# A change to a kernel

A Trainium2 kernel in raw Bass. Each change is traced through the code before it is run; then its result is given, and at the end why.

## The inputs

From the reference program:

~~~python
D_MODEL = 1024
BATCH = 1
SEQ = 512
DEPTH = 2
D_MLSTM = D_MODEL
N_MLSTM_HEADS = 4
MLSTM_HEAD_DIM = D_MLSTM // N_MLSTM_HEADS
D_CONV = D_MODEL
N_CONV_GROUPS = 8
D_MIX = D_MLSTM + D_CONV
D_IN_PROJ = 2 * D_MLSTM + 2 * D_CONV
MLSTM_CONV_K = 4
CONFORMER_CONV_K = 31
CHUNK = 128
D_FF = 4 * D_MODEL
N_ADA = 6
EPS = 1e-6
DEPTH_2 = 1
HEAD_DIM = 64
A_HEADS = 8
A_KV_HEADS = 2
IDX_HEADS = 8
IDX_DIM = 64
TOPK_MAX = 256
B_HEADS = 8
B_KV_HEADS = 2
WINDOW = 128
Q_BLOCK = 128
D_FF_2 = 4 * D_MODEL
ROPE_THETA = 10000.0
RMS_EPS = 1e-6
LN_EPS = 1e-6
A_Q = A_HEADS * HEAD_DIM
A_KV = A_KV_HEADS * HEAD_DIM
IDX_Q = IDX_HEADS * IDX_DIM
B_Q = B_HEADS * HEAD_DIM
B_KV = B_KV_HEADS * HEAD_DIM
SPLIT_SIZES = (A_Q, A_KV, A_KV, IDX_Q, IDX_DIM, IDX_HEADS, B_Q, B_KV, B_KV, D_MODEL, D_MODEL)
D_IN = sum(SPLIT_SIZES)
_drawn_inputs = setup_inputs
def setup_inputs(seed=0):
    out = dict(first_inputs(seed))
    for name, value in second_inputs(seed + 1).items():
        if name != "x":
            out[name + "_2"] = value
    return out
def setup_inputs(seed=0):
    import zlib
    import numpy as np
    out = dict(_drawn_inputs(seed))
    spreads = {}
    factors = {'b_conv_m': 4.332,
     'g_mh': 3.299,
     'b_dw': 3.629,
     'b_cn': 6.398,
     'attn_norm_w_2': 5.682,
     'idx_k_norm_w_2': 8.0,
     'idx_k_norm_b_2': 8.0,
     'sinks_2': 33.28,
     'mlp_norm_w_2': 3.331,
     'final_norm_w_2': 8.011}
    for name, (base, spread) in spreads.items():
        noise = np.random.default_rng([zlib.crc32(name.encode()), seed]).standard_normal(out[name].shape)
        drawn = base * np.exp(spread * noise) if base else spread * noise
        out[name] = __import__('jax').numpy.asarray(drawn.astype(out[name].dtype))
    for name, factor in factors.items():
        out[name] = (out[name] * factor).astype(out[name].dtype)
    return out
~~~

## The kernel

This version passes the check below. Parts that the changes do not touch are left out, as marked.

~~~python
from contextlib import ExitStack
import numpy as np
import concourse.bass as bass
from concourse import mybir
ALU = mybir.AluOpType
ACT = mybir.ActivationFunctionType
F32 = mybir.dt.float32
F32R = mybir.dt.float32r
P = 128
T = 512
D = 1024
NT = D // P
LAYERS = 2
HEADS = 4
BLK = T // P
FF = 4
# ... lines 17 to 36 left out
O_GLU, O_XM, O_V, O_Q, O_K, O_VT, O_Z, O_HEAD, O_OUTH, O_FF = 0, 16, 24, 32, 40, 48, 56, 64, 80, 88
FF_TILES = 16
LAYER_TILES = O_FF + FF * FF_TILES
# ... lines 40 to 47 left out
class Signal:
    def __init__(self, sem, layer=0, group=0):
        self.sem, self.layer, self.group = sem, layer, group
# ... lines 51 to 62 left out
        self.eng, self.sem, self.n, self.loops, self.began = eng, sem, 0, [], []
# ... lines 64 to 67 left out
    def wait(self, n=None):
        v = self.n if n is None else n
        for register, per in self.loops:
            v = register * per + v
        self.eng.wait_ge(self.sem, v)
# ... lines 73 to 133 left out
def layer_plan():
# ... lines 135 to 151 left out
    for g in range(FF):
        plan.hidden_group(O_FF + g * FF_TILES)
    assert len(plan.used) == LAYER_CHUNKS + 1
    return plan
LAYER = layer_plan()
# ... lines 157 to 159 left out
SELECTED = float(np.float32(-3e38))
# ... lines 161 to 171 left out
PAIR_OF = {o + m: p for p, o in enumerate(FIRST_OF) for m in range(2 if p != 2 else 1)}
# ... lines 173 to 187 left out
def second_plan():
    plan = Plan(width={CHUNK_OF[2]: NT * IK})
    plan.quad(FIRST_OF[0])
    for p, o in enumerate(FIRST_OF):
# ... lines 192 to 206 left out
def program(nc, w, out):
    ctx = ExitStack()
    with ctx:
        def sb(name, shape, dt=F32):
            return ctx.enter_context(nc.sbuf_tensor(name, shape, dt))
        def ps(name):
            return ctx.enter_context(nc.psum_tensor(name, [P, T], F32))
        def sem(name):
            return ctx.enter_context(nc.semaphore(name))
# ... lines 216 to 223 left out
        sb("head_room", [P, HEAD_ROOM])
        slots_f, slots_r = [], []
        for k, (start, end) in enumerate(zip(starts, starts[1:])):
            with nc.sbuf_tensor(f"slot{k}_f", [P, end - start], F32) as slot_f:
                slots_f.append(slot_f)
            slots_r.append(sb(f"slot{k}_r", [P, end - start], F32R))
        region_f, region_r = Region(slots_f, starts), Region(slots_r, starts)
        def tile(slot, t, n=T):
            return region_f[:, slot + t * T:slot + t * T + n]
        def tile_r(slot, t):
            return region_r[:, slot + t * T:slot + (t + 1) * T]
        with nc.sbuf_tensor("ring_f", [P, RING, KC, CW], F32) as ring_f:
            pass
        ring_low = sb("ring_low", [P, RING, KC, CW], F32R)
        ring_high = sb("ring_high", [P, RING, KC, CW], F32R)
        X = sb("X", [P, NT, T])
        ident = sb("ident", [P, P])
        ones = sb("ones", [P, P])
# ... lines 242 to 247 stand in the diff
        floor_rows = sb("floor_rows", [P, P])
        sqt = sb("sqt", [P, 2, T])
        va = sb("va", [P, 2, T])
        mod = [sb(f"mod{l}", [P, 48]) for l in range(LAYERS)]
        ada_acc = sb("ada_acc", [P, T])
        scale = sb("scale", [P, 4 * NT])
        shift = sb("shift", [P, 2 * NT])
        cact = sb("cact", [P, NT])
        small = sb("small", [P, 64])
        ident_sums = sb("ident_sums", [P, 2 * HEADS])
        one_gain = sb("one_gain", [P, 2, 2, 2])
        zero = small[:, 0:1]
        bgate = small[0:8, 1:2]
        bgate_all = small[:, 1:2]
        eps_col = small[:, 2:3]
        one_col = small[:, 3:4]
        idle = small[:, 4:5]
# ... lines 265 to 269 left out
        PB = [ps(f"product{i}") for i in range(4)]
        PM = [ps(f"side{i}") for i in range(4)]
# ... lines 272 to 286 left out
        first_rows = [ada_acc[:], sqt[:, 0, :]]
# ... lines 288 to 294 left out
        one_row = ones[0:HEADS, 0:1].to_broadcast([HEADS, T])
# ... lines 296 to 298 left out
        tap = [sqt[:, 0, :], sqt[:, 1, :], va[:, 0, :], va[:, 1, :]]
# ... lines 300 to 314 left out
        LG = [sqt[:, 0, :], sqt[:, 1, :], va[:, 0, :], va[:, 1, :]]
# ... lines 316 to 337 left out
        done = Signal(sem("product_done"), LAYER.used[-1], 2 * FF_CHUNKS)
        head_done = Signal(sem("head_product_done"), 3 * HEADS)
        taken = [Signal(sem(f"product_taken{b}"), LAYER_TILES // 4, FF_TILES // 4) for b in range(4)]
        consts = Signal(sem("constants_ready"))
        x_loaded = Signal(sem("x_loaded"))
        c_loaded = Signal(sem("c_loaded"))
        first_loaded = [Signal(sem(f"first_ada_loaded{k}")) for k in range(ADA_GLU)]
        c_cols = Signal(sem("c_columns"))
        c_act = Signal(sem("c_activated"))
        xt_done = Signal(sem("x_transposed"))
        params_loaded = Signal(sem("params_loaded"), 16 * PARAM_DMAS)
        cols_done = Signal(sem("param_columns_done"), 1)
        ada_loaded = [Signal(sem(f"ada_loaded{b}"), 0, 16 * ADA_GROUP) for b in range(2)]
        ada_used = Signal(sem("ada_used"), 0, ADA_GROUP)
        ada_summed = Signal(sem("ada_summed"), 0, ADA_GROUP)
        ada_cols = Signal(sem("ada_columns"), 0, ADA_GROUP)
        y_sq = Signal(sem("output_squares"), 2 * NT)
# ... lines 355 to 360 stand in the diff
        y_rstd = Signal(sem("output_rstd"), 2)
        y_spread = Signal(sem("output_rstd_spread"), 2)
        x_summed = Signal(sem("residual_squares_summed"), 2)
        x_root = Signal(sem("residual_root"), 2)
        x_rstd = Signal(sem("residual_rstd"), 2)
        x_spread = Signal(sem("residual_rstd_spread"), 2)
        pair_sums = Signal(sem("head_square_sums"), HEADS)
        r_ready = Signal(sem("rstd_ready"))
        x_ready = Signal(sem("x_ready"), 16)
        hv_ready = Signal(sem("h_value_ready"), 16)
        hh_ready = Signal(sem("h_high_ready"), 16)
        hs_ready = Signal(sem("h_split_ready"), 16)
        xmh_ready = Signal(sem("xm_high_ready"), 8)
        c4_ready = Signal(sem("short_conv_ready"), 8)
        xc_ready = Signal(sem("xc_ready"), 8)
        xch_ready = Signal(sem("xc_high_ready"), 8)
        xcs_ready = Signal(sem("xc_split_ready"), 8)
# ... lines 378 to 429 left out
        cols_2 = Signal(sem("second_columns_done"))
# ... lines 431 to 474 left out
        def params_bank(layer):
            return PM[3] if layer else PB[0]
# ... lines 477 to 482 left out
        def spread_bank(t):
            return (PB[2], PB[3], PM[2], PM[3])[t % 4]
# ... lines 485 to 488 left out
        def out_square(b, t):
            return tile(SF if b else SH, t)
        def gained_square(b, t):
            return tile(SB_ if b else SC, t)
        def cross(b, k):
            return tile(SA if b else SD, k)
        def wait(eng, place, signal, n):
            eng.wait_ge(signal.sem, place.value(signal, n))
# ... lines 497 to 509 left out
        def bank(o):
            return PB[o % 4]
        block = ctx.enter_context(nc.Block())
        @block.sync
        def _(sp):
# ... lines 515 to 517 left out
            def load(plan, i, src, dst=None):
# ... lines 519 to 521 left out
                sp.dma_start(slot if dst is None else dst(slot), src).then_inc(loaded[chunk_slot(i)].sem, 16)
# ... lines 523 to 540 left out
            def load_group(plan, i0, first, second, g, after=lambda c: None):
                load_quad(plan, i0, lambda r, c: first(r, c), 0, (g * D, g * D + CW))
                after(3)
                for p in range(2, 4):
                    load_pair(plan, i0 + 2 * p, lambda r, c: first(r, c), 0, g * D + p * CW)
# ... lines 546 to 562 left out
            def load_params(l):
# ... lines 564 to 566 left out
                def param(dst, src):
                    sp.dma_start(dst, src).then_inc(params_loaded.sem, 16)
# ... lines 569 to 576 left out
            for l in range(LAYERS):
# ... lines 578 to 608 left out
                for c, (r0, r1) in enumerate(((0, 2048), (2048, 3072))):
# ... lines 610 to 651 left out
            for r, name in enumerate(("attn_norm_w_2", "mlp_norm_w_2")):
# ... lines 653 to 658 left out
            for p, (col, n) in enumerate(PROJ):
# ... lines 660 to 670 left out
            for c, (b, p) in enumerate(BRANCHES):
# ... lines 672 to 687 left out
        def _(pool):
            pool.memset(ones[:], 1.0).then_inc(pool_sem, 1)
            pool.memset(ident[:], 0.0).then_inc(pool_sem, 1)
# ... lines 691 to 699 left out
            pool.affine_select(out=ident[:], in_=ident[:], compare_op=ALU.not_equal, fill=1.0, base=0,
# ... lines 701 to 718 left out
            def sum_outputs(place, b, t):
# ... lines 720 to 723 left out
                pool.tensor_tensor(out_square(b, 0), out_square(b, 0), out_square(b, t), ALU.add).then_inc(y_sums.sem, 1)
# ... lines 725 to 727 left out
                pool.tensor_tensor(gained_square(b, 0), gained_square(b, 0), gained_square(b, t),
# ... lines 729 to 816 left out
        def _(act):
            steps = Steps(act, act_sem)
            def high_part(place, plan, i):
# ... lines 820 to 824 left out
                act.activation(whole(ring_high[:, s, :, :], n), whole(ring_f[:, s, :, :], n),
                               ACT.Copy).then_inc(high_ready.sem, 1)
            class Ahead:
                def __init__(self, plan, made, first=0):
                    self.plan, self.made, self.first = plan, made, first
                def upto(self, place, n):
                    while self.made < self.first + n:
                        high_part(place, self.plan, self.made)
                        self.made += 1
                def of(self, place, i, last=None):
                    upto = i + AHEAD + 1
                    if last is not None:
                        upto = min(upto, last)
                    self.upto(place, upto - self.first)
            def square_root_next():
                steps.did(act.activation(idle, zero, ACT.Sqrt))
                steps.wait()
            def deviation(place, sums, n, signal, at=0):
                act.activation(root[:, at:at + sums.shape[1]], sums, ACT.Sqrt, bias=eps_col,
                               scale=1.0 / n).then_inc(signal.sem, 1)
            def output_stats(place, b, slot, gain, ready, weights):
                for t in range(NT):
                    if t < CHAINED - 1:
                        weights(t)
                    ready(t)
                    act.activation(out_square(b, t), tile(slot, t), ACT.Square).then_inc(y_sq.sem, 1)
                    if t < CHAINED:
# ... lines 852 to 857 stand in the diff
                weights(NT - 1)
                wait(act, place, x_summed, b + 1)
                deviation(place, x_sums, D, x_root, BLK)
            def split_high(place, n, ahead, move=None, value=lambda t: va[:, t % 2, :], begin=None):
                for t in range(NT):
                    if begin is not None and t == BLK:
                        begin()
                    if t == (0 if begin is None else BLK):
                        ahead.upto(place, AHEAD + 1)
                    wait(act, place, hv_ready, 8 * n + t + 1)
                    if move is not None:
                        ins = act.activation(tile_r(SA, t), value(t), ACT.Identity, bias=move(t))
                    else:
                        ins = act.activation(tile_r(SA, t), value(t), ACT.Copy)
                    ins.then_inc(hh_ready.sem, 1)
                ahead.upto(place, EARLY)
            def mlp_group(place, plan, ahead, i0, o0, stats=None, last=None):
                for t in range(NT):
                    ahead.of(place, i0 + t, last)
                    wait_done(act, place, plan, o0 + t)
                    if t >= 2:
                        wait_taken(act, place, o0 + t - 2)
                    act.activation(sqt[:, t % 2, :], bank(o0 + t)[:], ACT.Relu).then_inc(relu_ready.sem, 1)
                    if t:
                        hidden_high(place, o0, t - 1)
                hidden_high(place, o0, NT - 1)
                if stats is None:
                    ahead.of(place, i0 + FF_CHUNKS - 1 + EARLY - AHEAD, last)
                else:
                    def weights(t):
                        ahead.of(place, i0 + NT + t, last)
                    stats(lambda t: wait_taken(act, place, o0 + NT + t), weights)
            def hidden_high(place, o0, t):
                wait_taken(act, place, o0 + t)
                act.activation(tile_r(SC, t), va[:, t % 2, :], ACT.Copy).then_inc(fh_ready.sem, 1)
            def conv_high(place, t):
                wait(act, place, ca_ready, t + 1)
                act.activation(tile_r(SD, t), tile(SC, t), ACT.Copy).then_inc(cah_ready.sem, 1)
            class Taps:
                def __init__(self):
                    self.made = 0
                def first(self, place):
# ... lines 900 to 916 left out
            for s in range(BLK):
                ins = act.activation(region_f[:, SF + s * D:SF + (s + 1) * D], x_rows[:, s, :], ACT.Square,
                                     accum_out=x_sums[:, s:s + 1])
# ... lines 920 to 922 left out
            def first_rows_out(k):
# ... lines 924 to 926 left out
                act.activation(first_rows[k % 2], PM[0 if k % 2 == 0 else 3][:], ACT.Copy).then_inc(ada_summed.sem, 1)
            for l in range(LAYERS):
# ... lines 929 to 943 left out
                for p in range(4):
                    for t in (2 * p, 2 * p + 1):
                        ahead.of(place, I_GLU + 4 * p + t % 2)
                        if t == 4:
                            taps.first(place)
# ... lines 949 to 965 left out
                for t in range(NT):
# ... lines 967 to 971 left out
                    steps.did(act.activation(xm(t, CONV_M - 1, T), bank(o)[:], ACT.Copy))
                    steps.wait()
                    act.activation(tile_r(SG, t), bank(o)[:], ACT.Copy).then_inc(xmh_ready.sem, 1)
# ... lines 975 to 978 left out
                for hd in range(HEADS):
                    taps.make(place, 1)
                    for t in (2 * hd, 2 * hd + 1):
# ... lines 982 to 987 left out
                        act.activation(xm(t, CONV_M - 1, T), bank(o)[:], ACT.Copy).then_inc(taken[o % 4].sem, 1)
                    for t in (2 * hd, 2 * hd + 1):
                        wait(act, place, xc_ready, t + 1)
                        act.activation(tile_r(SG, t), tile(SF, t), ACT.Copy).then_inc(xch_ready.sem, 1)
                for t in range(NT):
# ... lines 993 to 995 left out
                    act.activation(tile(SH, t), bank(o)[:], ACT.Copy).then_inc(taken[o % 4].sem, 1)
                    if t % 2:
                        taps.make(place, 1)
                for hd in range(HEADS):
                    ahead.of(place, I_K + hd // 2)
                    wait_done(act, place, LAYER, O_K + 2 * hd + 1)
                    for t in (2 * hd, 2 * hd + 1):
                        o = O_K + t
                        act.activation(tile(SG, t), bank(o)[:], ACT.Copy).then_inc(taken[o % 4].sem, 1)
                    taps.make(place, 2)
                for j in range(8):
# ... lines 1007 to 1010 left out
                    for half, signal in ((0, vhalf_ready), (1, taken[o % 4])):
                        hd = 2 * (j % 2) + half
                        at = j // 2 * HEADS + hd
                        act.activation(vtok[:, j // 2, hd * 2 * P:(hd + 1) * 2 * P], bank(o)[:, half * 2 * P:(half + 1) * 2 * P],
                                       ACT.Copy, accum_out=v_sums[:, at:at + 1]).then_inc(signal.sem, 1)
# ... lines 1016 to 1028 left out
                for t in range(NT):
# ... lines 1030 to 1032 left out
                    if t == 2:
                        wait(act, place, acol_done, 1)
                        act.activation(a_cols, PM[1][:, 0:BLK * HEADS], ACT.Copy).then_inc(acol_ready.sem, 1)
# ... lines 1036 to 1054 left out
                def conv_share(t):
                    o = o_outa(t)
                    wait_done(act, place, LAYER, o)
                    act.activation(tile(SA, t), bank(o)[:], ACT.Copy).then_inc(taken[o % 4].sem, 1)
# ... lines 1059 to 1102 left out
                def head_out_high(t):
                    wait(act, place, hy_ready, t + 1)
                    act.activation(tile_r(SF, t), va[:, t % 2, :], ACT.Copy).then_inc(hyh_ready.sem, 1)
# ... lines 1106 to 1114 left out
                with act.Fori(0, FF - 1) as g:
                    steps.enter(g, 0)
                    mlp_group(Place(l, g), LAYER, Ahead(LAYER, I_FF + EARLY), I_FF, O_FF)
                    steps.leave(FF - 1)
                mlp_group(Place(l, FF - 1), LAYER, Ahead(LAYER, I_FF + EARLY), I_FF, O_FF,
# ... lines 1120 to 1123 left out
            def swap(src, dst, signal, quadrants=4):
                for q in range(quadrants):
                    p0, p1 = q * 32, (q ^ 1) * 32
                    act.activation(dst[p0:p0 + 32, :], src[p1:p1 + 32, :], ACT.Copy).then_inc(signal.sem, 1)
            def rope(r):
# ... lines 1129 to 1134 left out
                swap(bank(o), sqt[:, r % 2, :], swapped)
# ... lines 1136 to 1138 left out
            act.activation(ik_raw, bank(U_IK)[0:IK, :], ACT.Copy).then_inc(taken[U_IK % 4].sem, 1)
# ... lines 1140 to 1152 left out
            def token_values(k, o):
                ahead.of(place, CHUNK_OF[PAIR_OF[o]])
                wait_done(act, place, SECOND, o)
                act.activation(relu_s[k], bank(o)[:], ACT.Copy).then_inc(taken[o % 4].sem, 1)
            def values_out(k):
                act.wait_ge(vt_done.sem, k + 1)
                act.activation(VT[k], PM[3][:], ACT.Copy).then_inc(vt_ready.sem, 1)
# ... lines 1160 to 1187 left out
            def scores_out(u):
# ... lines 1189 to 1192 left out
                act.activation(PT[u % 4][:, 0:n], PM[2 + u % 2][:, 0:n], ACT.Copy).then_inc(pt_ready[0].sem, 1)
            def exponents(u):
# ... lines 1195 to 1199 left out
                act.activation(LG[u % 4][:, 0:n], LG[u % 4][:, 0:n], ACT.Exp, bias=neg_max(u), scale=-1.0,
                               accum_out=exp_sum(u)).then_inc(exp_ready.sem, 1)
# ... lines 1202 to 1206 left out
            def output_out(wd):
# ... lines 1208 to 1210 left out
                if wd < 4:
                    act.activation(ot_part(region_r, B_HIGH, wd), src, ACT.Copy).then_inc(ot_high.sem, 1)
                else:
                    act.activation(ot_part(region_f, OUT_A, wd), src, ACT.Copy).then_inc(taken[o % 4].sem, 1)
            def gate_out(t):
                o = u_gate(t)
                wait_done(act, place, SECOND, o)
                act.activation(tile(SF, t), bank(o)[:], ACT.Copy).then_inc(taken[o % 4].sem, 1)
# ... lines 1219 to 1243 left out
            for t in range(4):
                act.activation(tile_r(SA, t), region_f[:, OUT_A + t * T:OUT_A + (t + 1) * T],
                               ACT.Copy).then_inc(ot_rounded.sem, 1)
# ... lines 1247 to 1249 left out
            for t in range(NT):
# ... lines 1251 to 1256 left out
                act.activation(tile_r(SH, t), va[:, t % 2, :], ACT.Copy).then_inc(mix_high.sem, 1)
            def rows_out(t):
                wait(act, place, xt_done, NT + t + 1)
                act.activation(XT[:, :, t * P:(t + 1) * P], PM[t % 4][:].rearrange("p (s c) -> p s c", s=BLK),
                               ACT.Copy).then_inc(x_ready.sem, 1)
            square_root_next()
            for t in range(NT):
# ... lines 1264 to 1266 left out
                act.activation(tile_r(SA, t), X[:, t, :], ACT.Identity, scale=gain).then_inc(hh_ready.sem, 1)
# ... lines 1268 to 1274 left out
            def square_sums(k, s, part, signal):
                at = s % 2 * D // 2 if part.shape[1] < D else 0
                return act.activation(squares_2[:, at:at + part.shape[1]], part, ACT.Square,
                                      accum_out=square_cols(k)[:, s:s + 1]).then_inc(signal.sem, 1)
            with act.Fori(0, FF - 1) as g:
                steps.enter(g, 0)
                mlp_group(Place(LAYERS, g), SECOND, Ahead(SECOND, J_FF + EARLY), J_FF, U_FF)
# ... lines 1282 to 1297 left out
            mlp_group(Place(LAYERS, FF - 1), SECOND, Ahead(SECOND, J_FF + EARLY), J_FF, U_FF, last_rows, J_FF + FF_CHUNKS)
        @block.vector
        def _(dve):
            steps = Steps(dve, dve_sem)
            pending = []
            def ada_take():
                while pending:
                    place, k, dst = pending.pop()
                    wait(dve, place, ada_cols, k + 1)
                    settled(dve)
                    if k < ADA_UNITS:
                        steps.did(dve.tensor_copy(dst, PM[1][:, 0:4]))
                    else:
                        steps.did(dve.tensor_reduce(dst, PM[1][:].rearrange("p (c k) -> p c k", c=4),
                                                    mybir.AxisListType.X, ALU.add))
            def ada_unit(place, k, dst, slot=SG):
# ... lines 1314 to 1338 left out
                pending.append((place, k, dst))
# ... lines 1340 to 1353 left out
            def normalise(place, gain, move, last_gains):
                wait(dve, place, r_ready, 1)
                def value(t):
                    if t >= 2:
                        wait(dve, place, hs_ready, t - 1)
                    dve.scalar_tensor_tensor(va[:, t % 2, :], X[:, t, :], gain(t), rb,
# ... lines 1360 to 1372 left out
            def residual_product(place, b, slot, gain, t):
                k = t if t >= CHAINED else min(t, 1)
                ins = dve.scalar_tensor_tensor(cross(b, k), PM[2][:], gain(t), tile(slot, t), ALU.mult, ALU.mult)
                if t >= CHAINED:
                    ins.then_inc(cross_ready.sem, 1)
                    return
                steps.did(ins)
                if t == 0:
                    return
                steps.wait()
                ins = dve.tensor_tensor(cross(b, 0), cross(b, 0), cross(b, 1), ALU.add)
                if t < CHAINED - 1:
                    steps.did(ins)
                else:
                    ins.then_inc(cross_ready.sem, 1)
            def residual_beside(place, b, t):
                if t > CHAINED:
                    wait(dve, place, cross_ready, 3 * b + t - CHAINED + 1)
# ... lines 1391 to 1396 stand in the diff
                steps.did(dve.tensor_tensor(one_gain[:, b, :, 1], g, g, ALU.mult))
            def boundary(place, b, slot, n, gain, gain_next, move):
                sums, beside = PM[3], PB[2]
                v, q, u = (beside[:, k * BLK:(k + 1) * BLK] for k in range(3))
                by_kind = sums[:, 0:2 * BLK].rearrange("p (s k) -> p k s", k=2)
                r_out, r_x, w = inv_cols[:, 0:BLK], inv_cols[:, BLK:2 * BLK], root[:, 2 * BLK:3 * BLK]
                x0 = 8 * (b + 1)
                def scaled(t):
                    steps.did(dve.tensor_tensor(passing(t), tile(slot, t), rb_out, ALU.mult))
                def moved(t):
                    dve.scalar_tensor_tensor(X[:, t, :], passing(t), gain(t), X[:, t, :], ALU.mult,
                                             ALU.add).then_inc(x_ready.sem, 1)
                def value(t):
                    wait(dve, place, x_ready, x0 + t + 1)
                    dve.scalar_tensor_tensor(passing(t), X[:, t, :], gain_next(t), rb,
                                             ALU.mult, ALU.mult).then_inc(hv_ready.sem, 1)
                def low(t):
# ... lines 1414 to 1429 left out
                steps.did(dve.scalar_tensor_tensor(u, PB[1][:, 0:BLK], 2.0, w, ALU.mult, ALU.add))
# ... lines 1431 to 1454 left out
            def hidden(place, o0, k0, amid=None):
# ... lines 1456 to 1459 left out
                for t in range(NT):
# ... lines 1461 to 1463 left out
                    dve.scalar_tensor_tensor(va[:, t % 2, :], bank(o0 + t)[:], 0.0, sqt[:, t % 2, :],
# ... lines 1465 to 1470 left out
            def mlp_group(place, plan, o0, k0, between=None, first=None, final=None, amid=None):
                hidden(place, o0, k0, amid)
                wait(dve, Place(place.layer), y_cleared, 1)
                settled(dve)
                for t in range(NT):
                    if between is not None and t % 2 == 0:
                        between(t // 2)
                    o = o0 + NT + t
                    if first is not None:
                        first(t)
                    wait_done(dve, place, plan, o)
                    dve.tensor_tensor(tile(SE, t), bank(o)[:], tile(SE, t), ALU.add).then_inc(taken[o % 4].sem, 1)
                    if final is not None:
                        wait_taken(dve, place, o)
                        final(t)
            def conv_pair(place, t0, taps, weight, src, dst, bias, signal, counted, begin=0, end=None, beside={}):
                end = taps if end is None else end
                steps.wait()
                for k in range(begin, end):
                    if k in beside:
                        beside[k]()
                    for t in (t0, t0 + 1):
                        wk = cols[:, weight + k * NT + t:weight + k * NT + t + 1]
                        running = PM[2 + t % 2][:]
                        sum_in = tile(dst, t) if k == begin else running
                        sum_out = tile(dst, t) if k == end - 1 else running
# ... lines 1497 to 1515 left out
            steps.did(dve.tensor_scalar(neg_ident, ident[0:HEADS, 0:HEADS], -1.0, None, ALU.mult))
            steps.did(dve.tensor_tensor(gate_pick, ident[:, 0:8], ident[:, 40:48], ALU.add))
            for at in (80, 120):
                steps.wait()
                steps.did(dve.tensor_tensor(gate_pick, gate_pick, ident[:, at:at + 8], ALU.add))
            steps.did(dve.tensor_tensor(row_pick[:], ident[:, 0:8], ident[:, 32:40], ALU.add))
            for at in (64, 96):
                steps.wait()
                steps.did(dve.tensor_tensor(row_pick[:], row_pick[:], ident[:, at:at + 8], ALU.add))
# ... lines 1525 to 1532 left out
            for t in range(NT):
                wait(dve, Place(), xt_done, t + 1)
                dve.tensor_copy(X[:, t, :], PB[t % 4][:]).then_inc(x_ready.sem, 1)
# ... lines 1536 to 1539 left out
            for l in range(LAYERS):
# ... lines 1541 to 1553 left out
                def gate_gain(dst, m, g):
                    steps.did(dve.tensor_tensor(scale[:, dst * NT:(dst + 1) * NT], md[:, m * NT:(m + 1) * NT],
# ... lines 1556 to 1762 left out
                    dve.tensor_tensor(tile_r(SG, t), va[:, t % 2, :], tile_r(SF, t).bitcast(F32),
                                      ALU.subtract).then_inc(hys_ready.sem, 1)
                for t in range(NT):
                    if t >= 2:
                        wait(dve, place, hys_ready, t - 1)
                    dve.tensor_tensor(va[:, t % 2, :], tile(SG, t), PM[t // 2][:], ALU.mult).then_inc(hy_ready.sem, 1)
                    if t:
                        head_low(t - 1)
                head_low(NT - 1)
                for t in range(NT):
                    o = O_OUTH + t
                    if t % 2 == 0 and ADA_GLU + t // 2 < ADA_UNITS:
                        modulation(ADA_GLU + t // 2, SB_)
                    residual_beside(place, 0, t)
                    if l == 0 and t == 6:
                        ada_take()
                        add_bias(24, 40)
# ... lines 1780 to 1785 stand in the diff
                    wait_taken(dve, place, o)
                    residual_product(place, 0, SA, lambda u: scale[:, NT + u:NT + u + 1], t)
                boundary(place, 0, SA, 1, lambda t: scale[:, NT + t:NT + t + 1],
                         lambda t: scale[:, 2 * NT + t:2 * NT + t + 1], lambda t: shift[:, NT + t:NT + t + 1])
                with dve.Fori(0, FF - 1) as g:
                    per_group = DVE_GROUP if l == 0 else 0
                    steps.enter(g, per_group)
                    inner = Place(l, g)
                    def between(n):
                        ada_unit(inner, ADA_UNITS + n, mod[1][:, bass.ds(g * (4 * ADA_GROUP) + 4 * n, 4)])
                    mlp_group(inner, LAYER, O_FF, 0, between if l == 0 else None)
                    ada_take()
                    steps.leave(FF - 1)
                inner = Place(l, FF - 1)
                def late_unit(n):
                    if l == 0:
                        ada_unit(inner, ADA_UNITS + n, md[:, 4 * LATE_UNITS[n]:4 * LATE_UNITS[n] + 4])
                def last_between(n):
                    if l == 0 and n == 0:
                        ada_take()
# ... lines 1806 to 1813 stand in the diff
                    dve.wait_ge(cols_2.sem, 1)
                    steps.did(dve.tensor_copy(cols[:, 0:2 * NT], PM[0][:, 0:2 * NT]))
                    steps.did(dve.tensor_scalar(neg_sink, PM[0][:, 2 * NT:3 * NT], -1.0, None, ALU.mult))
                    steps.wait()
                    boundary(place, 1, SE, 0, lambda t: scale[:, 3 * NT + t:3 * NT + t + 1],
                             lambda t: cols[:, t:t + 1], None)
                else:
                    boundary(place, 1, SE, 0, lambda t: scale[:, 3 * NT + t:3 * NT + t + 1],
                             lambda t: scale[:, t:t + 1], lambda t: shift[:, t:t + 1])
            place = Place(LAYERS)
            wait(dve, place, hs_ready, NT)
            def rope(r, dst):
                o = ROPED[r]
                v, s = va[:, r % 2, :], sqt[:, r % 2, :]
                dve.wait_ge(swapped.sem, 4 * (r + 1))
                if r >= 2:
                    dve.wait_ge(roped.sem, ROPE_SUMS[r - 2])
                dve.tensor_tensor(v, bank(o)[:], C4, ALU.mult).then_inc(taken[o % 4].sem, 1)
# ... lines 1832 to 1834 left out
                for to, p0, p1 in dst:
# ... lines 1836 to 1906 left out
            def logits(u):
# ... lines 1908 to 1910 left out
                if wd < 4:
                    mask = mask_own if qb == 0 else mask_pair
                    first = neg_sink[:, h:h + 1]
                else:
                    mask = mask_own if qb == 0 else AM[qb][:, 0:n]
                    first = -SELECTED
# ... lines 1917 to 1919 left out
                if wd < 4:
                    dve.tensor_copy(LG[u % 4][:, n:n + 1], first).then_inc(sink_ready.sem, 1)
                dve.tensor_tensor_reduce(LG[u % 4][:, 0:n], PM[u % 2][:, 0:n], mask, -1.0 / 8, first,
# ... lines 1923 to 1984 left out
            for t in range(NT):
                o = U_OUT + t
                wait_done(dve, place, SECOND, o)
                dve.tensor_tensor(X[:, t, :], bank(o)[:], X[:, t, :], ALU.add).then_inc(taken[o % 4].sem, 1)
                wait_taken(dve, place, o)
                wait(dve, place, hh_ready, NT + t + 1)
                dve.scalar_tensor_tensor(tile_r(SB_, t), X[:, t, :], cols[:, NT + t:NT + t + 1],
# ... lines 1992 to 2009 left out
            with dve.Fori(0, FF - 1) as g:
                steps.enter(g, 0)
                inner = Place(LAYERS, g)
                hidden(inner, U_FF, 0)
                for n in range(2 * BLK):
                    add_rows(inner, n, lambda o, s: wait_done(dve, inner, SECOND, o))
                steps.leave(FF - 1)
            inner = Place(LAYERS, FF - 1)
            hidden(inner, U_FF, 0)
            for n in range(BLK):
                add_rows(inner, n, lambda o, s: wait_done(dve, inner, SECOND, o))
            dve.wait_ge(rope_loaded.sem, 16 * 9)
            for s in range(BLK):
                wait_taken(dve, inner, U_FF + NT + s)
# ... lines 2024 to 2027 left out
            for n in range(BLK, 2 * BLK):
                add_rows(inner, n, lambda o, s: dve.wait_ge(rows_done.sem, s + 1))
# ... lines 2030 to 2040 left out
        def _(pe):
# ... lines 2042 to 2045 left out
            def use_chunk(place, plan, i, jobs, need=None, width=P, amid=None):
                wait(pe, place, low_ready, plan.split(i))
                s = chunk_slot(i)
                for at, (o, parts, start, stop) in enumerate(jobs):
# ... lines 2050 to 2053 left out
                    for n, (kk, c, (hs, ls), k) in enumerate(parts):
# ... lines 2055 to 2087 left out
            def token_sums(sums, squares, start, stop):
                for s in range(BLK):
                    ins = pe.matmul(sums[:, s:s + 1], squares[:, s * P:(s + 1) * P], ones[:, 0:1],
                                    start=start and s == 0, stop=stop and s == BLK - 1)
                return ins
            def spread(dst, columns):
                for s in range(BLK):
                    ins = pe.transpose(dst[:, s * P:(s + 1) * P], columns[:, s:s + 1].to_broadcast([P, P]), ident[:])
                return ins
            def quarter_sums(dst, q, r, squares, start, stop):
                return pe.matmul(dst[32 * q:32 * q + 32, 0:P], one_hot[:, 7 - r:39 - r], squares, start=start, stop=stop)
            def quarter_spread(dst, q, r):
                rows_q = slice(32 * q, 32 * q + 32)
                return pe.matmul(dst, row_pick[rows_q, r:r + 1].to_broadcast([32, P]), inv_cols[rows_q, :],
                                 start=True, stop=True)
            def keep_busy(side, n):
                for _ in range(n):
                    pe.matmul(side[:], ident[:], ones[:, 0:1].to_broadcast([P, T]), start=True, stop=True)
            def narrow(dst, at, step, src, moving, start=False, stop=False):
                n = moving.shape[1]
                for s in range(BLK):
                    c = at + step * s
# ... lines 2110 to 2122 stand in the diff
                    ins = narrow(PM[3], 0, 2, out_square(b, t), one_gain[:, b, t - CHAINED, :], stop=last)
                    if last:
                        ins.then_inc(y_summed.sem, 1)
                    wait(pe, place, cross_ready, 3 * b + t - CHAINED + 2)
                    ins = narrow(PB[1], 0, 1, cross(b, t), ones[:, 0:1], stop=last)
                ins.then_inc(cross_summed.sem, 1)
                wait(pe, place, y_rstd, b + 1)
                spread(PM[1], inv_cols[:, 0:BLK]).then_inc(y_spread.sem, 1)
                keep_busy(PB[0], 1)
                wait(pe, place, x_rstd, b + 1)
                spread(PM[2], inv_cols[:, BLK:2 * BLK]).then_inc(x_spread.sem, 1)
                keep_busy(PB[0], 3)
            def params_columns(place, l):
                wait(pe, place, params_loaded, 16 * PARAM_DMAS)
                settled(pe)
                for r, n in ((0, V_BCN + NT), (1, P), (2, P), (3, (CONV_C - 28) * NT)):
                    ins = pe.transpose(params_bank(l)[:, r * P:r * P + n], rows[l][0:n, r, :], ident[0:n, 0:n])
# ... lines 2140 to 2154 left out
            def ada_columns(place, k):
                wait(pe, place, ada_summed, k + 2)
                for c in range(4):
                    part = ada_acc[:, c * P:(c + 1) * P]
                    if k < ADA_UNITS:
                        ins = pe.matmul(PM[1][:, c:c + 1], part, ones[:, 0:1], start=True, stop=True)
                    else:
                        ins = pe.transpose(PM[1][:, c * P:(c + 1) * P], part, ident[:])
                ins.then_inc(ada_cols.sem, 1)
            def mlp_group(place, plan, i0, o0, k0, between=None, amid=None, early=lambda p: None):
                h = Need(lambda k: wait(pe, place, hs_ready, 8 + k + 1))
                use_quad(place, plan, i0, o0, (SA, SB_), h)
                early(1)
                for p in range(2, 4):
                    use_pair(place, plan, i0 + 2 * p, o0 + 2 * p, (SA, SB_), h)
                    early(p)
                f = Need(lambda k: wait(pe, place, fs_ready, k0 + k + 1))
                for p in range(4):
                    use_pair(place, plan, i0 + 8 + 2 * p, o0 + NT + 2 * p, (SC, SD), f, amid if p == 3 else None)
                    if between is not None:
                        between(p)
            pe.wait_ge(consts.sem, 1)
            pe.wait_ge(c_loaded.sem, 16)
            pe.transpose(PM[0][:, 0:NT], c_rows, ident[0:NT, 0:NT]).then_inc(c_cols.sem, 1)
            for t in range(NT):
# ... lines 2180 to 2183 left out
                for s in range(BLK):
                    ins = pe.transpose(PB[t % 4][:, s * P:(s + 1) * P], x_rows[:, s, t * P:(t + 1) * P], ident[:])
                ins.then_inc(xt_done.sem, 1)
            for l in range(LAYERS):
# ... lines 2188 to 2230 left out
                def value_transposes(j):
# ... lines 2232 to 2235 left out
                    for q in range(4):
                        ins = pe.transpose(bank(O_VT + j)[:, q * P:(q + 1) * P],
                                           xm(4 * (j % 2) + q, CONV_M - 1 + j // 2 * P, P), ident[:])
                    ins.then_inc(vtr_done.sem, 1)
                moved = 0
                for i, kinds in ((I_GATE, (0, 1)), (I_GATE + 1, (2,))):
                    wait_loaded(pe, place, i)
                    weights = gate_weights(ring_f[:, chunk_slot(i), :, :], 2 * len(kinds))
                    for a, kind in enumerate(kinds):
# ... lines 2245 to 2262 left out
                def conv_mean(t):
# ... lines 2264 to 2271 left out
                    pe.matmul(PM[t % 2][:], ones[:], tile(SC, t), start=True, stop=True).then_inc(cmean.sem, 1)
# ... lines 2273 to 2289 left out
                for s in range(BLK):
                    ins = pe.transpose(PM[1][:, s * HEADS:(s + 1) * HEADS], a_row[:, s * P:(s + 1) * P],
                                       ident[0:HEADS, 0:HEADS])
# ... lines 2293 to 2418 left out
                for p in range(4):
                    use_half(place, LAYER, I_OUT + 8 + 2 * p, O_OUTH + 2 * p, (SF, SG), 0, y)
                    if l == 0 and p:
                        ada_columns(place, ADA_GLU + p - 1)
                    use_half(place, LAYER, I_OUT + 8 + 2 * p, O_OUTH + 2 * p, (SF, SG), 1, y,
                             (lambda: chained_sums(place, 0)) if p == 3 else None)
                    if l == 0 and p == 1:
                        params_columns(Place(1), 1)
                boundary(place, 0)
                def between_in(inner):
                    def between(p):
                        ada_columns(inner, ADA_UNITS + p)
                    return between if l == 0 else None
                with pe.Fori(0, FF - 1) as g:
                    mlp_group(Place(l, g), LAYER, I_FF, O_FF, 0, between_in(Place(l, g)))
                inner = Place(l, FF - 1)
                def late_columns(p):
                    if l == 0 and p in (1, 3):
# ... lines 2437 to 2442 stand in the diff
                boundary(place, 1)
            place = Place(LAYERS)
            need = Need(lambda k: wait(pe, place, hs_ready, k + 1))
            def values(k):
                o = (U_AV, U_BV)[k]
                wait_taken(pe, place, o)
                if k:
                    pe.wait_ge(vt_ready.sem, k)
                for s in range(BLK):
                    ins = pe.transpose(PM[3][:, s * P:(s + 1) * P], relu_s[k][:, s * P:(s + 1) * P], ident[:])
                ins.then_inc(vt_done.sem, 1)
            def index_scores(u):
                qb, h = u // IH + 1, u % IH
                b = h % 2 * HD
                if u == 0:
                    pe.wait_ge(ik_ready.sem, 2)
                if u >= 2:
                    pe.wait_ge(score_relu.sem, u - 1)
# ... lines 2461 to 2467 left out
            for p, (col, n) in enumerate(PROJ[:P_GATE]):
# ... lines 2469 to 2490 left out
                if p == 3:
                    wait_taken(pe, place, U_IK)
                    for s in range(BLK):
                        ins = pe.transpose(PM[0][:, s * IH:(s + 1) * IH], ik_raw[HD:IK, s * P:(s + 1) * P],
                                           ident[HD:IK, HD:IK])
                    ins.then_inc(ik_sums.sem, 1)
                    pe.matmul(PM[1][0:HD, :], ones[0:HD, 0:HD], ik_raw[0:HD, :], start=True, stop=True).then_inc(ik_sums.sem, 1)
                if p == 4:
                    pe.wait_ge(ik_squared.sem, 1)
                    pe.matmul(PM[2][0:HD, :], ones[0:HD, 0:HD], ik_tmp, start=True, stop=True).then_inc(ik_sums.sem, 1)
# ... lines 2501 to 2519 left out
            def transposes(u):
# ... lines 2521 to 2525 left out
                for s in range(unit_keys(u) // P):
                    ins = pe.transpose(PM[2 + u % 2][:, s * P:(s + 1) * P], LG[u % 4][:, s * P:(s + 1) * P], ident[:])
# ... lines 2528 to 2545 left out
            def side_job(n, parts=range(KC)):
                if n < GATE_JOBS:
                    wd, kh, m = n // 4, n // 2 % 2, n % 2
                    o, i = u_gate(2 * wd + m), CHUNK_OF[P_GATE + wd] + kh
                    first, last, need_of = kh == 0, kh == 1, lambda kk: None
                    operands = [(tile_r(SA, KC * kh + kk), tile_r(SB_, KC * kh + kk)) for kk in range(KC)]
                else:
# ... lines 2553 to 2555 left out
                    first, last, need_of = True, True, lambda kk: None if b else split_a(kk)
# ... lines 2557 to 2560 left out
                for kk in parts:
                    if kk == 0:
                        wait(pe, place, low_ready, SECOND.split(i))
                        if first:
                            wait_bank(pe, place, o)
                    need_of(kk)
                    ins = product(bank(o)[:], ring_high[:, s, kk, m * P:(m + 1) * P], ring_low[:, s, kk, m * P:(m + 1) * P],
                                  *operands[kk], first and kk == 0, last and kk == KC - 1)
# ... lines 2569 to 2591 left out
            def token_rows(*tiles):
                for t in tiles:
# ... lines 2594 to 2596 left out
                    for s in range(BLK):
                        ins = pe.transpose(PM[t % 4][:, s * P:(s + 1) * P], X[:, t, s * P:(s + 1) * P], ident[:])
# ... lines 2599 to 2650 left out
~~~

## The check

Each version is built for the chip and then run in the instruction-level simulator with its race detector on. The run must end, and the outputs must be finite and agree with the reference within bounds. A version can fail by a data race, a semaphore race, a deadlock, NaN or inf, wrong values, a read of memory that it has not written, or a refusal by the build. The simulator fills memory that was never written with NaN and refuses most reads of bytes that still belong to an earlier tile. The race detector takes semaphore waits and drains, with what follows from them, as order. Queue order serves between TensorE's matmuls and transposes, except in the row-tile case below; on another engine it does not order a compute instruction's write after an earlier compute instruction's read, whatever the distance. It also counts as data races, when nothing orders them, two engines on one PSUM bank and 32-partition quadrant, reads included; two matmuls from different row tiles of one tiling mode into one bank and quadrant; and two Pool instructions in which different Q7 cores both read or both write the same 16 partitions, the cores being counted from each operand's start partition. A wait on an engine's compute instruction covers its earlier compute instructions. Most reads of SBUF or PSUM bytes last written under another tensor's name are refused, padding included.

## Change 1, to the kernel above

~~~diff
--- before.py
+++ after.py
@@ -242,6 +242,7 @@
         upper = sb("upper", [P, P])
         param_cols = [sb(f"cols{l}", [P, T]) for l in range(LAYERS)]
         root = sb("root", [P, P])
+        chain_cols = sb("chain_cols", [P, 3 * BLK])
         inv_cols = sb("inv_cols", [P, P])
         one_hot = sb("one_hot", [P, 39])
         row_pick = sb("row_pick", [P, 8])
@@ -355,6 +356,8 @@
         yg_sq = Signal(sem("gained_squares"), 2 * CHAINED)
         y_sums = Signal(sem("output_square_sums"), 4 * (CHAINED - 1))
         cross_ready = Signal(sem("residual_products"), 2 * 3)
+        turned = Signal(sem("chained_squares_turned"), 2 * 3)
+        chain_ready = Signal(sem("chained_columns_ready"), 2 * 3)
         y_summed = Signal(sem("output_summed"), 2)
         cross_summed = Signal(sem("residual_products_summed"), 2)
         y_root = Signal(sem("output_root"), 2)
@@ -852,6 +855,12 @@
                         act.activation(gained_square(b, t), tile(slot, t), ACT.Square, scale=gain(t)).then_inc(yg_sq.sem, 1)
                     if CHAINED - 1 <= t < NT - 1:
                         weights(t)
+                    if t == NT - 2:
+                        wait(act, place, turned, 3 * b + 1)
+                        for s in range(BLK):
+                            ins = act.activation(sqt[:, 0, s * P:(s + 1) * P], PB[1][:, s * P:(s + 1) * P], ACT.Copy,
+                                                 accum_out=chain_cols[:, 2 * BLK + s:2 * BLK + s + 1])
+                        ins.then_inc(chain_ready.sem, 1)
                 square_root_next()
                 wait(act, place, y_summed, b + 1)
                 deviation(place, y_totals, D, y_root)
@@ -1391,6 +1400,12 @@
                 elif t:
                     steps.wait()
                 steps.did(dve.tensor_copy(PM[2][:], X[:, t, :]))
+            def chained_columns(place, b):
+                for k, bank_k in enumerate((PB[0], PM[0])):
+                    wait(dve, place, turned, 3 * b + 2 + k)
+                    by_token = chain_cols[:, 0:2 * BLK].rearrange("p (s k) -> p k s", k=2)[:, k, :]
+                    dve.tensor_reduce(by_token, bank_k[:].rearrange("p (s c) -> p s c", s=BLK), mybir.AxisListType.X,
+                                      ALU.add).then_inc(chain_ready.sem, 1)
             def gain_columns(b, dst):
                 steps.wait()
                 g = scale[:, dst * NT + CHAINED:(dst + 1) * NT]
@@ -1780,6 +1795,8 @@
                         pre_hidden()
                     if l == 0 and t == 4:
                         take_params(Place(1))
+                    if t == NT - 1:
+                        chained_columns(place, 0)
                     wait_taken(dve, place, o_outa(t))
                     wait_done(dve, place, LAYER, o)
                     dve.tensor_tensor(tile(SA, t), bank(o)[:], tile(SA, t), ALU.add).then_inc(taken[o % 4].sem, 1)
@@ -1806,8 +1823,12 @@
                         add_bias(40, 48)
                         post_hidden()
                         pre_mixer(mod[1], param_cols[1])
+                def before_last(t):
+                    residual_beside(place, 1, t)
+                    if t == NT - 1:
+                        chained_columns(place, 1)
                 late_unit(0)
-                mlp_group(inner, LAYER, O_FF, 0, last_between, first=lambda t: residual_beside(place, 1, t),
+                mlp_group(inner, LAYER, O_FF, 0, last_between, first=before_last,
                           amid=lambda: late_unit(1),
                           final=lambda t: residual_product(place, 1, SE, lambda u: scale[:, 3 * NT + u:3 * NT + u + 1], t))
                 if l == LAYERS - 1:
@@ -2110,13 +2131,20 @@
                     ins = pe.matmul(dst[:, c:c + n], src[:, s * P:(s + 1) * P], moving, start=start and s == 0,
                                     stop=stop and s == BLK - 1)
                 return ins
+            def turn_sums(dst, squares):
+                for s in range(BLK):
+                    ins = pe.transpose(dst[:, s * P:(s + 1) * P], squares[:, s * P:(s + 1) * P], ident[:])
+                ins.then_inc(turned.sem, 1)
             def chained_sums(place, b):
+                wait(pe, place, cross_ready, 3 * b + 1)
+                turn_sums(PB[1], cross(b, 0))
                 wait(pe, place, y_sums, 2 * (CHAINED - 1) * (b + 1))
-                narrow(PM[3], 0, 2, out_square(b, 0), ones[:, 0:1], start=True)
-                narrow(PM[3], 1, 2, gained_square(b, 0), ones[:, 0:1])
-                wait(pe, place, cross_ready, 3 * b + 1)
-                narrow(PB[1], 0, 1, cross(b, 0), ones[:, 0:1], start=True)
+                turn_sums(PB[0], out_square(b, 0))
+                turn_sums(PM[0], gained_square(b, 0))
             def boundary(place, b):
+                wait(pe, place, chain_ready, 3 * (b + 1))
+                pe.matmul(PM[3][:, 0:2 * BLK], ident[:], chain_cols[:, 0:2 * BLK], start=True, stop=False)
+                pe.matmul(PB[1][:, 0:BLK], ident[:], chain_cols[:, 2 * BLK:3 * BLK], start=True, stop=False)
                 for t in range(CHAINED, NT):
                     last = t == NT - 1
                     wait(pe, place, y_sq, NT * b + t + 1)
@@ -2437,6 +2465,7 @@
                         ada_columns(inner, ADA_UNITS + p // 2)
                 mlp_group(inner, LAYER, I_FF, O_FF, 0, None, lambda: chained_sums(place, 1), late_columns)
                 if l == LAYERS - 1:
+                    wait(pe, place, chain_ready, 3 * 2)
                     pe.wait_ge(params_2.sem, 16 * 5)
                     pe.transpose(PM[0][:, 0:2 * NT], rows_2, ident[0:2 * NT, 0:2 * NT])
                     pe.matmul(PM[0][:, 2 * NT:3 * NT], ones[0:1, :], sink_row, start=True, stop=True).then_inc(cols_2.sem, 1)
~~~

### Trace

1. The diff, in order.
- New SBUF `chain_cols`, [P, 12] F32, 48 bytes per partition.
- New semaphores `turned` and `chain_ready`, 6 per layer each.
- ACT, `output_stats` at t = 6: waits `turned` 3b+1, makes four Copies PB[1] to `sqt[:, 0]` with accumulators in `chain_cols` 8..11, one `chain_ready`.
- DVE, new `chained_columns`: two reduces, PB[0] and PM[0] into interleaved columns 0..7, one `chain_ready` each.
- DVE calls it at t = 7 for b = 0, and through `before_last` for b = 1.
- PE, `chained_sums`: transposes into PB[1], PB[0], PM[0] replace the narrow matmuls. `boundary` first waits `chain_ready` 3(b+1), then puts the columns into PM[3] and PB[1] through `ident`.
- PE, last layer: a `chain_ready` wait of 6 before `rows_2` goes into PM[0].

2. Constants. `cross_ready` gets one increment at t = CHAINED-1 and one for each later t; its size `2 * 3` and `one_gain`'s two entries give CHAINED = 6. The chained tiles are 0..5, and 6 and 7 stay direct. `y_sums` wait: 10(b+1), matching 4*5 per layer. These agree.

3. Do the values match? The old narrow gave token p of block s the sum over the source's partitions. Now the transpose puts tokens on partitions and channels on 128 free elements, and the free-axis sum gives the same quantity. The reduce sees [P,4,128] and writes [P,4]. For k = 0 the destination is columns 0,2,4,6; for k = 1 it is 1,3,5,7. The old narrow used at = 0 or 1, step 2: the same places. Cross sums go to 8..11, then PB[1] columns 0..3. `ident.T @ chain_cols` reproduces them. The layout holds.

4. Accumulation bits. `start=True` on PM[3][:, 0:8] clears the bank and sets eight columns; the later narrows at t = 6 and 7, n = 2, use start false and add onto columns 0..7. PB[1] works likewise on 0..3. The Trainium skill's PSUM page says a matmul without first_mm adds where the bit is set. No other group opens in either bank meanwhile: the intervening PE writes shown go elsewhere. The final stop remains on t = 7.

5. Is PB[1] or PB[0] still holding a product at the transposes? For b = 0, p = 3 covers outputs 86 and 87, banks 2 and 3; outputs 84 and 85 were in banks 0 and 1. `cross_ready` 3b+1 comes from DVE at t = 5, after its adds for t = 4 and 5 read both banks and `wait_taken` passed. For b = 1 the outputs are 100 and 101 against 102 and 103: the same banks. The first wait in `chained_sums` is exactly that one, and now precedes all three transposes.

6. PM[0]. At b = 0 the visible earlier reader is DVE's `PM[t // 2]` at t = 0, 1, before the OUTH loop, so covered by `cross_ready`. Earlier ACT accesses are covered by `y_sums`, since Pool sums follow ACT squares. Ada columns use PM[1], parameters PM[3], the residual copy PM[2]. The ada unit body is left out; PE takes columns at p = 1, 2, 3, so the units at DVE t = 0, 2, 4 precede the t = 5 signal in any case. For b = 1 the late units are before and amid `hidden`, also earlier. In the last layer `rows_2` overwrites PM[0]: the new wait for 6 comes first and includes both DVE reduces.

7. Later writes of PB[0] and PB[1]. `keep_busy(PB[0], 1)` and the `start=True` matmul into PB[1] both follow the `chain_ready` wait, after all ACT and DVE reads. During those reads PE fills only PB[2] and PB[3]. ACT reads PB[1] while DVE reads PB[0] or PM[0]: separate banks.

8. Is `sqt[:, 0]` still live when ACT writes its scratch? At b = 1, ACT's relu wrote it at t = 6 of `hidden`, DVE read it, and `hidden_high(7)` waited on a later DVE instruction. At b = 0, ACT has waited for taken t = 6, so earlier DVE reads are finished, and `turned` covers PE's earlier reads. DVE's `passing` tiles are defined in left-out lines; even if they include this buffer, the scaled tiles need the spread from PE, issued after `chain_ready`. The next relu write follows products that PE issues after the same wait. No gap appears.

9. Semaphore counts. For l = 0, b = 0: PE gives `turned` 1, 2, 3; ACT waits 1, DVE waits 2 and 3. For b = 1: waits 4, 5, 6. Layer 1, b = 0: 7, 8, 9. `chain_ready` has increments from two engines, but PE waits only 3, 6, 9, 12, each needing every increment so far, and a next increment needs a later `turned`. A partial mixture therefore cannot satisfy a wait.

10. `chain_cols` reuse. DVE and ACT overwrite it for b = 1 only after `turned` 4 or more, later on PE than the boundary matmuls that read it. ACT's columns 8..11 and DVE's 0..7 are disjoint. All twelve are written before the first matmul.

11. Could the chain lock up? PE amid needs DVE t = 5, then Pool sums of ACT squares 0..5, all ahead of the new ACT and DVE waits. DVE t = 7 waits `turned` 3b+3 before product 87: PE reaches those transposes without needing tile 7 taken. ACT at t = 6 has `weights(6)` before its wait; the old `y_sq` 8 also stood behind `weights(6)`, so the boundary already depended on it. PE's last-layer wait for 6 needs DVE t = 7, which is inside `mlp_group`, before DVE's `cols_2` wait. No cycle.

12. Legality. Transposes are F32 into F32 PSUM. ACT Copy with accumulator reads PSUM and writes SBUF; DVE reduce reads one PSUM operand. Two semaphores and 48 bytes are small; the full totals are left out.

13. Weighing. The riskiest new access is PE's transpose into PM[0] while DVE may still be busy there; `wait(pe, place, cross_ready, 3 * b + 1)` closes the front and the added `chain_ready` wait closes the back. Remaining doubt lies in hidden users of PM[0] and `sqt`. The forecast is that the version passes.

Verdict before the run: it passes the check (chance of passing: 84 in 100).

### Result

The version passed the check. It also gave the right result on a Trainium2 chip.

## Why change 1 passed

A near version failed with a data race:

~~~text
PsumBankConflict: PSUM bank conflict (core 0): DVE READ(side0) and the earlier PE WRITE(side0) both use PSUM bank 4, partitions 0-31, and nothing orders them: the earlier instruction is PE instruction #6480 and engine DVE is only synchronized with PE instructions through #6466.
Prior Instruction I-15146 :  PE Matmult out=[dt.float32@side0_set+16:[[512, 128], [1, 8]]] in=[dt.float32@slot7_f_set+1892:[[4096, 1], [1, 8]], dt.float32@ones_set:[[128, 1], [1, 128]]] start_tensor_calc=True stop_tensor_calc=True tile_size=(32, 128) tile_position=(0, 0)  update:S[second_columns_done]++1
[cut]
~~~

From that version to this one:

~~~diff
--- before.py
+++ after.py
@@ -2466,4 +2466,5 @@
                 mlp_group(inner, LAYER, I_FF, O_FF, 0, None, lambda: chained_sums(place, 1), late_columns)
                 if l == LAYERS - 1:
+                    wait(pe, place, chain_ready, 3 * 2)
                     pe.wait_ge(params_2.sem, 16 * 5)
                     pe.transpose(PM[0][:, 0:2 * NT], rows_2, ident[0:2 * NT, 0:2 * NT])
~~~

The place most easily broken is PM[0] (`side0`) in the last layer. `turn_sums(PM[0], gained_square(b, 0))` fills it, and DVE reads it in `chained_columns`. Soon after, PE writes the same bank again with the `rows_2` transpose and the `sink_row` matmul. PE's queue order does not hold those writes behind a DVE read. The wait in `boundary` comes only after both.

The line `wait(pe, place, chain_ready, 3 * 2)` closes this. The value 6 in the layer needs all six of its increments, so both b = 1 reduces and ACT's four copies are done before PE touches PM[0].

The near version lacks that line. Its message names the PE write that updates `second_columns_done`, which is the `sink_row` matmul #6480, and a DVE read synchronized only through #6466. The message does not print the DVE instruction. It is likely the `tensor_reduce` of PM[0], since the later DVE reads printed follow `dve.wait_ge(cols_2.sem, 1)`.

The deciding rule comes from the check text: two engines on one bank and quadrant must be ordered, reads included. The Trainium skill's PSUM page says the chip raises `PSUM_COLLISION` and colliding readers mostly get wrong data. The overwrite could also destroy the transposed squares. The near version on a chip: not run.

The trace in hindsight. Step 6 decided it: it found the `rows_2` overwrite of PM[0] and the wait for 6 that includes both reduces. Step 7 is false in "During those reads PE fills only PB[2] and PB[3]". While ACT reads PB[1], PE may also be writing PB[0] and PM[0] through the next two `turn_sums` calls; those are different banks, so the conclusion stands. The semaphore values 3, 6, 9, 12 and CHAINED = 6 recount correctly. Step 6 on earlier PM[0] users and step 8 on "taken t = 6" at b = 0 and on `passing` rest on left-out lines. The simulator pass settles those doubts for the checker, and the chip run shows a right result there.

To carry over. When a change gives a PSUM bank a new reader on another engine, find the next PE write to that bank, including in branches taken only in the last layer, and check that a wait covering the read stands before that write, not merely before a later consumer.
